# A change to a kernel

A Trainium2 kernel in Tile for eight cores. Each change is traced through the code before it is run; then its result is given, and at the end why.

## The inputs

From the reference program:

~~~python
D_MODEL = 1024
BATCH = 1
SEQ = 1024
DEPTH = 1
N_META = 16
BLOCK_Q = 128
META_PAD = BLOCK_Q - N_META
ATTN_HEADS = 8
HEAD_DIM = 64
ATTN_WIDTH = ATTN_HEADS * HEAD_DIM
CONV_GROUPS = 8
CONV_WIDTH = 512
CONV_K = 3
D_FF = 2816
NORM_EPS = 1e-6
IN_SPLITS = (ATTN_WIDTH, ATTN_WIDTH, ATTN_WIDTH, ATTN_HEADS,
             CONV_WIDTH, CONV_WIDTH, CONV_WIDTH, D_MODEL, D_MODEL)
IN_COLS = ATTN_WIDTH * 3 + ATTN_HEADS + CONV_WIDTH * 3 + D_MODEL * 2
kernel_name = "hybrid_fox_shortconv_macaron_layer"
_drawn_inputs = setup_float32
def setup_float32(seed: int = 0) -> dict:
    key = jax.random.key(0)
    ks = jax.random.split(key, 24)
    nrm = lambda k, shape, scale: jax.random.normal(k, shape, jnp.float32) * scale
    gain = lambda k: 1.0 + 0.05 * jax.random.normal(k, (DEPTH, D_MODEL), jnp.float32)
    return {
        "x": nrm(ks[0], (BATCH, SEQ, D_MODEL), 1.0),
        "meta_tokens": nrm(ks[1], (N_META, D_MODEL), 1.0),
        "w_in": nrm(ks[2], (DEPTH, D_MODEL, IN_COLS), D_MODEL ** -0.5),
        "b_forget": nrm(ks[3], (DEPTH, ATTN_HEADS), 0.1),
        "conv_w": nrm(ks[4], (DEPTH, CONV_K, CONV_WIDTH), CONV_K ** -0.5),
        "w_attn_branch": nrm(ks[5], (DEPTH, ATTN_WIDTH, D_MODEL), ATTN_WIDTH ** -0.5),
        "w_conv_branch": nrm(ks[6], (DEPTH, CONV_WIDTH, D_MODEL), CONV_WIDTH ** -0.5),
        "w_out": nrm(ks[7], (DEPTH, D_MODEL, D_MODEL), D_MODEL ** -0.5),
        "g_ffn1_pre": gain(ks[8]),
        "g_ffn1_post": gain(ks[9]),
        "w_ffn1_in": nrm(ks[10], (DEPTH, D_MODEL, 2 * D_FF), D_MODEL ** -0.5),
        "w_ffn1_out": nrm(ks[11], (DEPTH, D_FF, D_MODEL), D_FF ** -0.5),
        "g_mix_pre": gain(ks[12]),
        "g_mix_post": gain(ks[13]),
        "g_ffn2_pre": gain(ks[14]),
        "g_ffn2_post": gain(ks[15]),
        "w_ffn2_in": nrm(ks[16], (DEPTH, D_MODEL, 2 * D_FF), D_MODEL ** -0.5),
        "w_ffn2_out": nrm(ks[17], (DEPTH, D_FF, D_MODEL), D_FF ** -0.5),
    }
def setup_float32(seed=0):
    import zlib
    import numpy as np
    out = dict(_drawn_inputs(seed))
    spreads = {}
    factors = {'b_forget': 2.966, 'g_ffn2_post': 3.631}
    for name, (base, spread) in spreads.items():
        noise = np.random.default_rng([zlib.crc32(name.encode()), seed]).standard_normal(out[name].shape)
        drawn = base * np.exp(spread * noise) if base else spread * noise
        out[name] = __import__('jax').numpy.asarray(drawn.astype(out[name].dtype))
    for name, factor in factors.items():
        out[name] = (out[name] * factor).astype(out[name].dtype)
    return out
def setup_inputs():
    return {k: jnp.asarray(v).astype(jnp.bfloat16) for k, v in setup_float32(0).items()}
~~~

## The kernel

This version passes the check below. Parts that the changes do not touch are left out, as marked.

~~~python
import numpy as np
import ml_dtypes
import concourse.bass as bass
from concourse import mybir
from concourse.libnrt import PhysicalAddress, get_dma_mask_from_physical, logical_to_physical_core_id
FP = mybir.dt.float32
BF = mybir.dt.bfloat16
I32 = mybir.dt.int32
ACT = mybir.ActivationFunctionType
OP = mybir.AluOpType
AX = mybir.AxisListType
ET = mybir.EngineType
EPS = 1e-6
D = 1024
FH = 1408
NF = 11
T = 272
CHUNKS = ((0, 2), (2, 5), (5, 8), (8, 11))
def input_shard_spec():
    return {}
def _core_table():
    tab = np.zeros((8, 7, 8), np.float32)
# ... lines 23 to 35 left out
def _masks():
    out = np.zeros((4, 128, 4, 128), np.float32)
    q = np.arange(128)
    for m in range(4):
        for j in range(4):
            if j == m:
                out[m, :, j, :] = np.where(q[None, :] <= q[:, None], 0.0, 1e30)
            elif j > m:
                out[m, :, j, :] = 1e30
    return out.reshape(4, 128, 512).astype(ml_dtypes.bfloat16)
def kernel(tc, ins, outs):
    nc = tc.nc
    out_d = outs[0]
    pe, act, dve, pool, sp = nc.tensor, nc.scalar, nc.vector, nc.gpsimd, nc.sync
# ... lines 50 to 52 left out
    ):
        def st(shape, dt, name, tag=None, bufs=1):
            return sb.tile(shape, dt, name=name, tag=tag or name, bufs=bufs)
        def pmm(name, shape=(128, 512), dt=FP):
            return ps.tile(list(shape), dt, name=name, tag="b", bufs=7)
        def pT(name, shape=(128, 512), dt=FP):
            return ps.tile(list(shape), dt, name=name, tag="t", bufs=1)
# ... lines 60 to 67 left out
        xt = [st([128, D], BF, "xa"), st([128, D], BF, "xb"), st([16, D], BF, "xm", "mx2")]
        sp.dma_start(out=xt[0][:], in_=x_d[bass.ds(g * 128, 128), :])
        sp.dma_start(out=xt[2][:], in_=ins["meta_tokens"][:, :])
        ident = st([128, 128], BF, "ident")
        act.dma_start(out=ident[:], in_=ident_d[:, :])
        vecs1 = st([8, 128], BF, "vecs1")
        act.dma_start(out=vecs1[:], in_=ins["g_ffn1_pre"][0].rearrange("(k p) -> k p", p=128))
        act.preload_act_table(ACT.Silu)
        sp.dma_start(out=xt[1][:], in_=x_d[bass.ds(896 - g * 128, 128), :])
        pend, W = {}, {}
        last = [None]
        def mm(*args, **kw):
            last[0] = pe.matmul(*args, **kw)
        def piece(key, shape, tag, src, part=None):
            def go():
                if key not in W:
                    W[key] = st(shape, BF, "_".join(str(i) for i in key) if isinstance(key, tuple) else key, tag)
                t = W[key][:] if part is None else W[key][:, part]
                ins_ = sp.dma_start(out=t, in_=src)
                if last[0] is not None:
                    tc.add_manual_dep(ins_.ins, last[0].ins.name,
                                      mybir.DependencyInfo(mybir.DependencyClass.Sync, mybir.DependencyReason.DATA))
            pend.setdefault(key, []).append(go)
        def load(*keys):
            for k in keys:
                for go in pend.pop(k):
                    go()
        for n, name in ((1, "w_ffn1_in"), (2, "w_ffn2_in")):
            w = ins[name][0].rearrange("(k p) c -> p k c", p=128)
            for c, (lo, hi) in enumerate(CHUNKS):
                for ab in range(2):
                    piece((f"w{n}in", c, ab), [128, 8, 128 * (hi - lo)], f"win{c}{ab}",
                          w[:, :, bass.ds(f * FH + ab * 2816 + lo * 128, 128 * (hi - lo))])
        KCH = {1: CHUNKS, 2: [(i, min(i + 2, NF)) for i in range(0, NF, 2)]}
        KTAG = {1: [f"wout{c}" for c in range(4)], 2: ["wk", "wv", "wq", "wcc", "wci", "wcb"]}
# ... lines 103 to 106 left out
        def wout(n, k):
            c = [i for i, (lo, hi) in enumerate(KCH[n]) if lo <= k < hi][0]
            return W[f"w{n}out", c][:, k - KCH[n][c][0], :]
        WM = ((0, 4), (4, 8), (8, 11))
        for i, (lo, hi) in enumerate(WM):
            piece(("wm", i), [128, hi - lo, 256], ("tg0", "tg1", "mx0")[i],
                  ins["w_ffn1_out"][0][bass.ds(f * FH + lo * 128, 128 * (hi - lo)), bass.ds(g * 256, 256)].rearrange("(k p) c -> p k c", p=128))
        for ph, name, tag in (("f1", "g_ffn1_post", "gb"), ("mx", "g_mix_post", "xa"), ("f2", "g_ffn2_post", "xb")):
# ... lines 115 to 123 left out
        for name, key, tag in (("wba", "w_attn_branch", "wout0"), ("wbc", "w_conv_branch", "wout1")):
            for i, row in ((0, f * 256), (1, 256 - f * 256)):
                piece(name, [128, 4, 512], tag,
                      ins[key][0][bass.ds(row, 256), bass.ds(f * 512, 512)].rearrange("(k p) c -> p k c", p=128), slice(2 * i, 2 * i + 2))
        for i in range(2):
            piece(("wo", i), [128, 2, D], f"wout{2 + i}",
                  ins["w_out"][0][bass.ds(f * 512 + 256 * i, 256), :].rearrange("(k p) c -> p k c", p=128))
        for c in range(4):
            load(("w1in", c, 0), ("w1in", c, 1))
        load(*[("wm", i) for i in range(3)])
        load(*[("w1out", i) for i in range(4)])
        load(("gpost", "f1"))
        vecs = st([22, 128], BF, "vecs")
        for i, n in enumerate(("g_mix_pre", "g_ffn2_pre")):
            sp.dma_start(out=vecs[8 * i:8 * i + 8, :], in_=ins[n][0].rearrange("(k p) -> k p", p=128))
        for j in range(3):
            sp.dma_start(out=vecs[16 + 2 * j:18 + 2 * j, :],
                         in_=ins["conv_w"][0, j, bass.ds(f * 256, 256)].rearrange("(k p) -> k p", p=128))
        load("wf")
        bfb = st([128, 4], BF, "bfb")
        sp.dma_start(out=bfb[:], in_=ins["b_forget"][0:1, bass.ds(f * 4, 4)].to_broadcast([128, 4]))
        tab = st([128, 56], FP, "tab")
        sp.dma_start(out=tab[:], in_=tab_d[bass.ds(pid, 1), :].to_broadcast([128, 56]))
        tri = st([128, 128], FP, "tri")
        sp.dma_start(out=tri[:], in_=tri_d[:, :])
        onesf = st([128, 128], FP, "onesf")
        pool.memset(onesf[:], 1.0)
        warm = st([128, 512], BF, "warm", "hid1")
        dve.memset(warm[:], 0.0)
        h = [st([128, D], FP, "h0"), st([128, D], FP, "h1")]
        OFF, NT = (0, 144, 128), (128, 128, 16)
        CS = (slice(0, 144), slice(144, 272))
        CM = (slice(0, 128), slice(128, 272))
        LO = (0, 16)
        xn = st([128, 8, T], BF, "xn")
        KT = st([67, 8, 4, 128], BF, "KT")
        KM = st([67, 4, 16], BF, "KM")
        VT = st([128, 8, 256], BF, "VT")
        VM = st([16, 256], BF, "VM")
        bsall = [st([128, 8, 4], FP, f"bsall{s}") for s in range(2)]
# ... lines 164 to 175 left out
        ):
            sems = iter(cc.sems)
            def pair_send(dst, src):
                sem = next(sems)
                for arm in tc.SwitchCoreId([ET.Pool], n=128):
                    ph = arm.pa.phys
                    to = PhysicalAddress.from_phys(ph ^ 1)
                    cc.remote_dma(dst, src, remote_sem=sem, pid=to.pnc, routing_id=to.rid,
                                  dma_engine_mask=get_dma_mask_from_physical(ph, ph ^ 1))
                cc.wait_inc(sem, 16, acquire=[dst])
            def bcast(dst, src):
                sem = next(sems)
                inc = cc.remote_dma_broadcast_einops(dst, src, remote_sem=sem, repeat="R p f -> S p R f")
                cc.wait_inc(sem, inc, acquire=[dst])
            def mates(arm):
                r = arm.logical % 8
                base = arm.logical - r
                return r, [logical_to_physical_core_id(base + i, arm.node_id_4, trn_type="TRN2") for i in range(8)]
            def quad_masks(ph, targets):
                taken, res = 0, [0] * len(targets)
                for i in sorted(range(len(targets)), key=lambda i: bin(get_dma_mask_from_physical(ph, targets[i])).count("1")):
                    free = get_dma_mask_from_physical(ph, targets[i]) & ~taken
                    mine = [e for e in range(16) if free >> e & 1][:4]
                    assert len(mine) == 4
                    res[i] = sum(1 << e for e in mine)
                    taken |= res[i]
                return res
            def quad_send(parts, acquire):
                sem = next(sems)
                for arm in tc.SwitchCoreId([ET.Pool], n=512):
                    r, phys = mates(arm)
                    targets = [phys[2 * i + r % 2] for i in range(4)]
                    trs = []
                    for tp, mask in zip(targets, quad_masks(arm.pa.phys, targets)):
                        to = PhysicalAddress.from_phys(tp)
                        pcs = [([s], [bass.Dst(d, rid=to.rid, pnc=to.pnc, write_sem=sem.sem)]) for d, s in parts(r // 2)]
                        trs.append(bass.RemoteDMATransfer(dma_engine_mask=mask, pieces=pcs))
                    cc.remote_dma_fused(trs)
                cc.wait_inc(sem, 16, acquire=acquire)
            waiting = []
            def spawn(delay, gen):
                item = [delay, gen]
                waiting.append(item)
                return item
            def tick():
                for item in list(waiting):
                    if item[0] > 0:
                        item[0] -= 1
                    elif next(item[1], "end") == "end":
                        waiting.remove(item)
            def finish(*items):
                for item in items:
                    if item in waiting:
                        waiting.remove(item)
                        for _ in item[1]:
                            pass
            def bc(v, n):
                return v.unsqueeze(2).to_broadcast([128, v.shape[1], n])
            def kappa(mul):
                return 2 / (0.703952253 ** 3 * mul)
            def rstd(ss, n, mul, name, eng=pool):
                v, a, r = (st([128, 1], FP, f"{i}{name}", f"nw{i}", 3)[0:n, :] for i in "var")
                eng.tensor_scalar(v, ss[0:n, 0:1], EPS * kappa(mul) ** 2, ss[0:n, 1:2], OP.add, OP.add)
                eng.tensor_scalar(r.bitcast(I32), v.bitcast(I32), -0.5, float(0x5F1FFFF9), OP.mult, OP.add)
                eng.tensor_scalar(a, r, r, v, OP.mult, OP.mult)
                eng.tensor_scalar(r, a, -2.38924456, r, OP.add, OP.mult)
                eng.tensor_scalar(a, r, r, v, OP.mult, OP.mult)
                eng.tensor_scalar(r, a, -3 / 0.703952253 ** 2, r, OP.add, OP.mult)
                return r
            HALF = (slice(0, 512), slice(512, 1024))
            def sums(name):
                return st([128, 2], FP, f"ss{name}", "ss", 6)
            def sumsq(ss, src, n, c, mul, name):
                jk = st([128, 512], BF, f"jk{name}{c}", "jk", 2)
                act.activation(jk[0:n, :], src, ACT.Square, scale=kappa(mul) / 32.0, accum_out=ss[0:n, c:c + 1])
            def to_feat(xs, n, s, c, gain, tp):
                k = slice(4 * c, 4 * c + 4)
                for kk in range(4 * c, 4 * c + 4):
                    pe.transpose(tp[:, kk - 4 * c, 0:n], xs[0:n, kk * 128:(kk + 1) * 128], ident[0:n, 0:n])
                dve.tensor_tensor(xn[:, k, OFF[s]:OFF[s] + n], tp[:, :, 0:n], bc(gain[:, k], n), OP.mult)
            def feat_tiles(name):
                return [pmm(f"tp{name}{c}", (128, 4, 128), BF) for c in range(2)]
            def pre_norm(src, s, ss, gain, name):
                n = NT[s]
                r = rstd(ss, n, 1.0, name)
# ... lines 261 to 276 left out
            gv1 = st([128, 8], FP, "gv1")
            ssx = {s: sums(f"x{s}") for s in (0, 2, 1)}
            xs0 = {s: st([128, D], BF, f"xsx{s}", ("xs", "xs", "P")[s], 2) for s in (0, 2, 1)}
            r0 = {}
            for s in (0, 2, 1):
                pool.memset(ssx[s][:, 1:2], 0.0)
            jkx = st([128, D], BF, "jkx", "mx1")
            act.activation(jkx[:], xt[0][:], ACT.Square, scale=kappa(1.0) / 32.0, accum_out=ssx[0][:, 0:1])
            jkm = st([16, D], BF, "jkm", "PT", 2)
            dve.scalar_tensor_tensor(jkm[:], xt[2][:], kappa(1.0) ** 2 / D, xt[2][:], OP.mult, OP.mult, accum_out=ssx[2][0:16, 0:1])
            act.activation(jkx[:], xt[1][:], ACT.Square, scale=kappa(1.0) / 32.0, accum_out=ssx[1][:, 0:1])
            r0[0] = rstd(ssx[0], 128, 1.0, "x0", dve)
            r0[2] = rstd(ssx[2], 16, 1.0, "x2", pool)
            r0[1] = rstd(ssx[1], 128, 1.0, "x1", pool)
            for c in range(2):
                dve.tensor_scalar(xs0[0][:, HALF[c]], xt[0][:, HALF[c]], r0[0], None, OP.mult)
            dve.tensor_copy(gv1[:], gps[:, 0:8])
            act.mul(xs0[2][0:16, :], xt[2][:], r0[2])
            act.mul(xs0[1][:], xt[1][:], r0[1])
            def in_feat(s):
                tp = feat_tiles(f"x{s}")
                for c in range(2):
                    to_feat(xs0[s], NT[s], s, c, gv1, tp[c])
# ... lines 300 to 302 left out
            def ffn_in(ph, n_, m, s):
                c = [i for i, (lo, hi) in enumerate(CHUNKS) if lo <= m < hi][0]
                o = (m - CHUNKS[c][0]) * 128
                cs = CS[s] if ph == "f1" else slice(OFF[s], OFF[s] + 128)
                n = cs.stop - cs.start
                if m == 0:
                    hid[s] = st([128, NF, n], BF, f"hid{ph}{s}", f"hid{s}")
                pab = pmm(f"ab{ph}{m}{s}")
                for ab in range(2):
                    for k in range(8):
                        mm(pab[:, 256 * ab:256 * ab + n], W[f"w{n_}in", c, ab][:, k, o:o + 128], xn[:, k, cs], start=k == 0, stop=k == 7)
                sil = st([128, 144], BF, f"sil{ph}{m}{s}", "sil", 2)
                act.activation(sil[:, 0:n], pab[:, 0:n], ACT.Silu)
                dve.tensor_tensor(hid[s][:, m, :], sil[:, 0:n], pab[:, 256:256 + n], OP.mult)
            own = {}
            def proj_out(ph, s, c, nk, x, w, scale, tick=None):
                po = pmm(f"po{ph}{s}{c}")
                for k in range(nk):
# ... lines 321 to 324 left out
                if c:
                    dve.tensor_scalar(o[:], po[:], scale, None, OP.mult)
                else:
                    act.mul(o[:], po[:], scale)
                pair_send(rv[ph, s, c][:], o)
                own[s, c] = o
            def ffn_out(ph, n_, s, c, tick=None):
                proj_out(ph, s, c, NF, lambda k: hid[s][:, k, 0:128], lambda k: wout(n_, k), 1.0, tick)
            def post(ph, s, n, src, dst, mul, add, nxt):
                y = st([128, D], BF, f"y{ph}{s}", "P", 2)
                ss = sums(f"{ph}{s}")
                for c in range(2):
                    add(y, c)
                if s == 2:
                    yield
                for c in range(2):
                    sumsq(ss, y[0:n, HALF[c]], n, c, mul, f"{ph}{s}")
                yg = st([128, D], BF, f"yg{ph}{s}", "xs", 2)
                (pool if s == 2 else dve).tensor_tensor(yg[0:n, :], y[0:n, :], W["gpost", ph][0:n, :], OP.mult)
                yield
                r = rstd(ss, n, mul, f"{ph}{s}")
                yield
                if s == 2:
                    pool.tensor_scalar(yg[0:n, :], yg[0:n, :], r, None, OP.mult)
                    pool.tensor_tensor(dst[0:n, :], yg[0:n, :], src[0:n, :], OP.add)
                    yield
                    yield
                else:
                    for c in range(2):
                        dve.scalar_tensor_tensor(dst[:, HALF[c]], yg[0:n, HALF[c]], r, src[:, HALF[c]], OP.mult, OP.add)
                    yield
                if nxt is not None:
                    for c in range(2):
                        sumsq(nxt, dst[:, HALF[c]], n, c, 1.0, f"{ph}{s}n")
                    yield
            def pair_add(ph, s):
                def add(y, c):
                    dve.tensor_tensor(y[:, HALF[c]], own[s, c][:], rv[ph, s, c][:], OP.add)
                return add
            def chain_to(ph, s, src, dst, mul, gain):
                ss = sums(f"{ph}{s}n")
                yield from post(ph, s, 128, src, dst, mul, pair_add(ph, s), ss)
                yield from pre_norm(dst, s, ss, gain, f"{ph}{s}n")
            def meta_chain(gain):
                v = rvm[:].rearrange("p (g f) c -> p f g c", f=2)
                def add(y, c):
                    gs = slice(2 * c, 2 * c + 2)
                    pool.tensor_tensor(y[0:16, HALF[c]].rearrange("p (g c) -> p g c", g=2), v[:, 0, gs], v[:, 1, gs], OP.add)
                hm = st([16, D], BF, "hm", "mx1")
                ss = sums("mn")
                yield from post("f1", 2, 16, xt[2], hm, 0.5, add, ss)
                yield from pre_norm(hm, 2, ss, gain, "mn")
            ffn_in("f1", 1, 0, 0)
            in_feat(1)
            ffn_in("f1", 1, 1, 0)
            for m in range(2):
                ffn_in("f1", 1, m, 1)
            for m in range(2, 5):
                ffn_in("f1", 1, m, 0)
            for m in range(2, 5):
                ffn_in("f1", 1, m, 1)
            for m in range(5, 11):
                ffn_in("f1", 1, m, 0)
            for m in range(5, 7):
                ffn_in("f1", 1, m, 1)
            pm = pmm("pm")
            for k in range(NF):
# ... lines 392 to 395 left out
            for c in range(2):
                ffn_out("f1", 1, 0, c)
            gps2 = pmm("gps2", (128, 1024), BF)
            pe.transpose(gps2[:, 0:22], vecs[:], ident[0:22, 0:22])
            gv = st([128, 22], FP, "gv")
            act.copy(gv[:], gps2[:, 0:22])
            gmx, gf2, cw = gv[:, 0:8], gv[:, 8:16], gv[:, 16:22]
            cm = spawn(1, meta_chain(gmx))
            ca = spawn(3, chain_to("f1", 0, xt[0], h[0], 0.5, gmx))
            load("wk")
            for m in range(7, 11):
                ffn_in("f1", 1, m, 1)
                load(*(("wv", "wq"), ("wcc",), ("wci",), ("wcb", "wga"))[m - 7])
                tick()
            load("wgc")
            for c in range(2):
                ffn_out("f1", 1, 1, c, tick)
                tick()
            finish(ca)
            cb = spawn(4, chain_to("f1", 1, xt[1], h[1], 0.5, gmx))
            Ks = [st([67, 4, 128], BF, f"Ks{s}") for s in range(2)]
            Vs = [st([128, 256], BF, f"Vs{s}") for s in range(2)]
            Qt = [st([67, 4, 128], BF, f"Qt{s}") for s in range(2)]
            for s in range(2):
                pool.memset(Qt[s][64:67, :, :], -1.0)
            msum = st([128, 4], FP, "msum")
            tg = [st([128, 2, 4, 128], BF, f"tg{i}") for i in range(2)]
            ue = [st([128, 2, 130], BF, f"ue{i}") for i in range(2)]
            cbs = [st([128, 256], BF, f"cbs{i}") for i in range(2)]
            um = st([128, 4], BF, "um")
            tails = st([128, 8], BF, "tails")
            def wsum(src, row, n, name):
                tmp = st([128, n, 8], FP, f"wt{name}", "wt", 2)
                dst = st([128, n], FP, f"ws{name}", "ws", 6)
                dve.tensor_tensor(tmp[:], src, tab[:, 8 * row:8 * row + 8].unsqueeze(1).to_broadcast([128, n, 8]), OP.mult)
                dve.tensor_reduce(dst[:], tmp[:], AX.X, OP.add)
                return dst
            def forget(s):
                parts = ((1, 128), (2, 16)) if s else ((0, 128),)
                zp = pmm(f"zp{s}")
                for i, (t, n) in enumerate(parts):
                    for k in range(8):
                        mm(zp[0:n, 4 * i:4 * i + 4], xn[:, k, OFF[t]:OFF[t] + n], W["wf"][:, k, :], start=k == 0, stop=k == 7)
                zs = st([128, 8], FP, f"zs{s}", "zs")
                spl = st([128, 8], FP, f"spl{s}", "spl")
                for i, (t, n) in enumerate(parts):
                    dve.tensor_tensor(zs[0:n, 4 * i:4 * i + 4], zp[0:n, 4 * i:4 * i + 4], bfb[0:n, :], OP.add)
                for i, (t, n) in enumerate(parts):
                    act.activation(spl[0:n, 4 * i:4 * i + 4], zs[0:n, 4 * i:4 * i + 4], ACT.Softplus, scale=-1.0)
                yield
                yield
                cp = pmm(f"cp{s}")
                for i, (t, n) in enumerate(parts):
                    mm(cp[:, 8 * i:8 * i + 4], onesf[0:n, :], spl[0:n, 4 * i:4 * i + 4], start=True, stop=True)
                    mm(cp[0:n, 8 * i + 4:8 * i + 8], tri[0:n, 0:n], spl[0:n, 4 * i:4 * i + 4], start=True, stop=True)
                bss = st([128, 4], FP, f"bss{s}")
                cum = st([128, 8], FP, f"cum{s}", "cum")
                dve.tensor_copy(bss[:], cp[:, 0:4])
                for i, (t, n) in enumerate(parts):
                    dve.tensor_copy(cum[0:n, 4 * i:4 * i + 4], cp[0:n, 8 * i + 4:8 * i + 8])
                if s:
                    dve.tensor_copy(msum[:], cp[:, 8:12])
                bcast(bsall[s][:], bss[:])
                yield
                yield
                yield
                yield
                G = st([128, 8], FP, f"G{s}", "G")
                bsv = [b[:].rearrange("p r h -> p h r") for b in bsall]
                ws_ = [wsum(bsv[i], row, 4, f"g{s}{i}") for i, row in (((0, 1), (1, 2)) if s else ((0, 0),))]
                prev = cum
                for w in ws_:
                    dve.tensor_tensor(G[:, 0:4], prev[:, 0:4], w[:], OP.add)
                    prev = G
                if s:
                    dve.tensor_tensor(G[0:16, 4:8], cum[0:16, 4:8], msum[0:16, :], OP.subtract)
                aug = st([128, 8, 3], BF, f"aug{s}", "aug")
                g1 = st([128, 8], FP, f"g1{s}", "g1")
                for i, (t, n) in enumerate(parts):
                    q = slice(4 * i, 4 * i + 4)
                    dve.tensor_copy(aug[0:n, q, 0], G[0:n, q])
                    dve.tensor_tensor(g1[0:n, q], G[0:n, q], aug[0:n, q, 0], OP.subtract)
                    dve.tensor_copy(aug[0:n, q, 1], g1[0:n, q])
                    dve.tensor_tensor(aug[0:n, q, 2], g1[0:n, q], aug[0:n, q, 1], OP.subtract)
                yield
                for i, (t, n) in enumerate(parts):
                    ap_ = pmm(f"augp{s}{i}")
                    for hh in range(4):
                        mm(ap_[64:67, n * hh:n * hh + n], aug[0:n, 4 * i + hh, :], ident[0:n, 0:n], start=True, stop=True)
                    dst = KM if i else Ks[s]
                    dve.tensor_copy(dst[64:67, :, :], ap_[64:67, 0:4 * n].rearrange("p (h n) -> p h n", h=4))
                blk = (lambda gg: gg) if s == 0 else (lambda gg: 7 - gg)
                quad_send(lambda gg: [(KT[:, blk(gg)], Ks[s][:]), (VT[:, blk(gg), :], Vs[s][:])],
                          [KT[:, 0:4], VT[:, 0:4]] if s == 0 else [KT[:, 4:8], VT[:, 4:8]])
            def proj(name, w, m, cs):
                p = pmm(name)
                n = cs.stop - cs.start
                for k in range(8):
                    mm(p[:, 0:n], w[:, k, m * 128:(m + 1) * 128], xn[:, k, cs], start=k == 0, stop=k == 7)
                return p
            def k_unit(s, m):
                kp = proj(f"kp{s}{m}", W["wk"], m, CM[s])
                for hh in range(2):
                    eng = act.copy if hh else dve.tensor_copy
                    eng(Ks[s][0:64, 2 * m + hh, :], kp[64 * hh:64 * hh + 64, LO[s]:LO[s] + 128])
                    if s:
                        eng(KM[0:64, 2 * m + hh, :], kp[64 * hh:64 * hh + 64, 0:16])
            def v_unit(t):
                vp = pmm(f"vp{t}")
                n = NT[t]
                for k in range(8):
                    mm(vp[0:n, 0:256], xn[:, k, OFF[t]:OFF[t] + n], W["wv"][:, k, :], start=k == 0, stop=k == 7)
                act.copy((Vs + [VM])[t][:], vp[0:n, 0:256])
            def q_unit(s, m):
                qp = proj(f"qp{s}{m}", W["wq"], m, slice(OFF[s], OFF[s] + 128))
                for hh in range(2):
                    if hh:
                        act.mul(Qt[s][0:64, 2 * m + hh, :], qp[64 * hh:64 * hh + 64, 0:128], -0.125)
                    else:
                        dve.tensor_scalar(Qt[s][0:64, 2 * m + hh, :], qp[64 * hh:64 * hh + 64, 0:128], -0.125, None, OP.mult)
# ... lines 516 to 529 left out
            def gate_unit(s, i, m):
                gp = proj(f"gp{i}{m}{s}", (W["wga"], W["wgc"])[i], m, slice(OFF[s], OFF[s] + 128))
                act.activation(tg[i][:, s, m, :], gp[:, 0:128], ACT.Tanh, scale=0.5)
            zc = st([128, 2, 2, 128], BF, "zc")
            def conv_out():
                tv = tlall[:].rearrange("p r (s x) -> p s x r", s=2)
                ha = wsum(tv[:, 0], 3, 4, "ta")
                wm_ = st([128, 4], FP, "wmt")
                dve.tensor_tensor(wm_[:], um[:], tab[:, 48:49].to_broadcast([128, 4]), OP.mult)
                dve.tensor_tensor(ha[:], ha[:], wm_[:], OP.add)
                hb = wsum(tv[:, 0], 4, 4, "tb0")
                hb2 = wsum(tv[:, 1], 5, 4, "tb1")
                dve.tensor_tensor(hb[:], hb[:], hb2[:], OP.add)
                for i in range(2):
                    dve.tensor_copy(ue[i][:, 0, 0:2], ha[:, 2 * i:2 * i + 2])
                    dve.tensor_copy(ue[i][:, 1, 0:2], hb[:, 2 * i:2 * i + 2])
                yield
                for i in range(2):
                    cy = st([128, 2, 128], BF, f"cy{i}", "cy", 2)
                    dve.tensor_scalar(cy[:], ue[i][:, :, 0:128], cw[:, i:i + 1], None, OP.mult)
                    dve.scalar_tensor_tensor(cy[:], ue[i][:, :, 1:129], cw[:, 2 + i:3 + i], cy[:], OP.mult, OP.add)
                    dve.scalar_tensor_tensor(cy[:], ue[i][:, :, 2:130], cw[:, 4 + i:5 + i], cy[:], OP.mult, OP.add)
                    dve.tensor_tensor(zc[:, :, i, :], cy[:], cbs[i][:].rearrange("p (b n) -> p b n", b=2), OP.mult)
                    yield
                pair_send(zcr[:], zc)
            def mix_proj(s, loads):
                fg = spawn(0, forget(s))
                tick()
                units = [lambda m=m: k_unit(s, m) for m in range(2)] + [lambda: v_unit(s)]
                if s:
                    units.append(lambda: v_unit(2))
                units += [lambda m=m: q_unit(s, m) for m in range(2)] + [lambda i=i: conv_unit(s, i) for i in range(2)]
                for i, u in enumerate(units):
                    load(*loads.get(i, ()))
                    u()
                    tick()
                return fg
            fa = mix_proj(0, {2: [("w2in", 0, 0)], 4: [("w2in", 0, 1)], 6: [("w2in", 1, 0)]})
            for i in range(2):
                for m in range(4):
                    gate_unit(0, i, m)
                    if m == 1:
                        load((("w2in", 1, 1), "maskA")[i])
                    tick()
            load("maskB")
            finish(fa, cb, cm)
            fb = mix_proj(1, {0: ["wba"], 2: ["wbc"], 4: [("wo", 0)], 6: [("wo", 1)]})
            load(("gpost", "mx"), ("gpost", "f2"))
            bcast(tlall[:], tails[:])
            co = spawn(4, conv_out())
            ms, m0, lsum, P, oz, opp = {}, {}, {}, {}, {}, {}
            def meta_scores(b):
                mp = pmm(f"mp{b}")
                for hh in range(4):
                    mm(mp[:, 16 * hh:16 * hh + 16], Qt[b][:, hh, :], KM[:, hh, :], start=True, stop=True)
                ms[b] = st([128, 4, 16], FP, f"ms{b}")
                act.copy(ms[b][:], mp[:, 0:64].rearrange("p (u k) -> p u k", u=4))
                m0[b] = st([128, 4], FP, f"m0{b}")
                dve.tensor_reduce(m0[b][:], ms[b][:], AX.X, OP.min)
                lsum[b] = st([128, 4, 3], FP, f"lsum{b}")
                oz[b] = st([128, 2, 128], BF, f"oz{b}")
            def att_s(b, hh):
                nb = 4 + 4 * b
                u = f"{b}{hh}"
                S = [pmm(f"S{u}{q}") for q in range(1 + b)]
                mq = st([128, 2], FP, f"mq{u}", "mq", 2)
                for q in range(1 + b):
                    masked = q == b
                    mm(S[q][:], Qt[b][:, hh, :], KT[:, 4 * q:4 * q + 4, hh, :], start=True, stop=not masked)
                    if masked:
                        mm(S[q][:], ident[:], W["mask" + "AB"[b]][:], start=False, stop=True)
                    dve.tensor_reduce(mq[:, q:q + 1], S[q][:], AX.X, OP.min)
                nm, ri = (st([128, 1], FP, f"{i}{u}", i, 2) for i in ("nm", "ri"))
                dve.tensor_scalar(nm[:], mq[:, 0:1], m0[b][:, hh:hh + 1], mq[:, b:b + 1], OP.min, OP.min)
                p = st([128, 128 * nb + 16], BF, f"P{u}", "P", 2)
                for q in range(1 + b):
                    act.activation(p[:, 512 * q:512 * q + 512], S[q][:], ACT.Exp, bias=nm[:], scale=-1.0, accum_out=lsum[b][:, hh, q + 1:q + 2])
                act.activation(p[:, 128 * nb:128 * nb + 16], ms[b][:, hh, :], ACT.Exp, bias=nm[:], scale=-1.0, accum_out=lsum[b][:, hh, 0:1])
                P[b, hh] = p, ri
            def att_n(b, hh):
                p, ri = P[b, hh]
                ls = lsum[b][:, hh, :]
                if b:
                    dve.tensor_scalar(ri[:], ls[:, 0:1], ls[:, 1:2], ls[:, 2:3], OP.add, OP.add)
                else:
                    dve.tensor_tensor(ri[:], ls[:, 0:1], ls[:, 1:2], OP.add)
                dve.reciprocal(ri[:], ri[:])
                dve.tensor_scalar(p[:], p[:], ri[:], None, OP.mult)
            def att_t(b, hh):
                nb = 4 + 4 * b
                u = f"{b}{hh}"
                p = P[b, hh][0]
                pt = st([128, 9, 128], BF, f"PT{u}", "PT", 2)
                for q in range(1 + b):
                    tp = pmm(f"ptp{u}{q}", (128, 8, 128), BF)
                    for j in range(4):
                        last[0] = pe.transpose(tp[:, j, :], p[:, (4 * q + j) * 128:(4 * q + j + 1) * 128], ident[:])
                    if q == 0:
                        pe.transpose(tp[0:16, 4, :], p[:, 128 * nb:128 * nb + 16], ident[:])
                    eng = dve.tensor_copy if q == b else act.copy
                    eng(pt[:, 4 * q:4 * q + 4, :], tp[:, 0:4, :])
                    if q == 0:
                        act.copy(pt[0:16, 8, :], tp[0:16, 4, :])
                if hh % 2 == 0:
                    opp[b] = pT(f"op{u}")
                at = opp[b][64 * (hh % 2):64 * (hh % 2) + 64, 0:128]
                for kb in range(nb):
                    mm(at, VT[:, kb, hh * 64:(hh + 1) * 64], pt[:, kb, :], start=kb == 0, stop=False)
                mm(at, VM[:, hh * 64:(hh + 1) * 64], pt[0:16, 8, :], start=False, stop=True)
                if hh % 2:
                    act.copy(oz[b][:, hh // 2, :], opp[b][:, 0:128])
            mxt = {}
            def branch(b):
                br = [pmm(f"br{b}{i}") for i in range(2)]
                for i, w in enumerate((W["wba"], W["wbc"])):
                    for m in range(4):
                        for k in range(4):
                            if i:
                                src = zc[:, b, k, :] if k < 2 else zcr[:, b, k - 2, :]
                            else:
                                src = oz[b][:, k, :] if k < 2 else ozr[b][:, k - 2, :]
                            mm(br[i][:, 128 * m:128 * m + 128], w[:, k, m * 128:(m + 1) * 128], src,
                                      start=k == 0, stop=k == 3)
                mx = [st([128, 512], BF if i == 2 else FP, f"mx{i}{b}", f"mx{i}") for i in range(3)]
                for i in range(2):
                    dve.scalar_tensor_tensor(mx[i][:], tg[i][:, b].rearrange("p m n -> p (m n)"), 1.0,
                                             br[i][:], OP.add, OP.mult)
                dve.tensor_tensor(mx[2][:], mx[0][:], mx[1][:], OP.add)
                mxt[b] = mx[2]
            def w_out(b):
                for c in range(2):
                    proj_out("mx", b, c, 4, lambda k: mxt[b][:, k * 128:(k + 1) * 128], lambda k: W["wo", k // 2][:, k % 2, :], 0.5)
            finish(fa)
            meta_scores(0)
            att_s(0, 0)
            att_s(0, 1)
            att_n(0, 0)
            load(("w2out", 0), ("w2out", 1))
            tick()
            att_s(0, 2)
            att_n(0, 1)
            att_t(0, 0)
            tick()
            att_s(0, 3)
            att_n(0, 2)
            att_t(0, 1)
            load(("w2out", 2))
            tick()
            finish(fb)
            meta_scores(1)
            att_s(1, 0)
            att_n(0, 3)
            att_t(0, 2)
            tick()
            att_t(0, 3)
            pair_send(ozr[0][:], oz[0])
            load(("w2out", 3))
            att_s(1, 1)
            att_n(1, 0)
            tick()
            finish(co)
            att_t(1, 0)
            load(("w2out", 4))
            att_s(1, 2)
            att_n(1, 1)
            att_t(1, 1)
            load(("w2out", 5))
            branch(0)
            att_s(1, 3)
            att_n(1, 2)
            w_out(0)
            cA = spawn(2, chain_to("mx", 0, h[0], h[0], 1.0, gf2))
            att_t(1, 2)
            load(("w2in", 2, 0))
            tick()
            att_n(1, 3)
            att_t(1, 3)
            pair_send(ozr[1][:], oz[1])
            tick()
            for i in range(2):
                for m in range(4):
                    gate_unit(1, i, m)
                    tick()
                if i == 0:
                    load(("w2in", 2, 1))
            branch(1)
            load(("w2in", 3, 0))
            finish(cA)
            ffn_in("f2", 2, 0, 0)
            w_out(1)
            cB = spawn(4, chain_to("mx", 1, h[1], h[1], 1.0, gf2))
            for m in range(1, NF):
                ffn_in("f2", 2, m, 0)
                if m == 1:
                    load(("w2in", 3, 1))
                tick()
            for c in range(2):
                ffn_out("f2", 2, 0, c)
                tick()
            finish(cB)
            def send_out(b):
                o = st([128, D], BF, f"otok{b}", f"mx{b}")
                yield from post("f2", b, 128, h[b], o, 0.5, pair_add("f2", b), None)
                sem = next(sems)
                for arm in tc.SwitchCoreId([ET.Pool, ET.SP], n=512):
                    r, phys = mates(arm)
                    to = PhysicalAddress.from_phys(phys[0])
                    gg, half = r // 2, slice(64 * (r % 2), 64 * (r % 2) + 64)
                    blk = gg if b == 0 else 7 - gg
                    cc.remote_dma(outbuf[half, blk, :], o[half, :], remote_sem=sem, pid=to.pnc, routing_id=to.rid,
                                  dma_engine_mask=quad_masks(arm.pa.phys, [phys[0]])[0])
                    if r == 0:
                        cc.wait_inc(sem, 4 * 8, acquire=[outbuf[:, 4 * b:4 * b + 4, :]])
                        sp.dma_start(out=out_d[0][512 * b:512 * b + 512, :].rearrange("(b p) c -> p b c", p=128),
                                     in_=outbuf[:, 4 * b:4 * b + 4, :])
            oA = spawn(4, send_out(0))
            for m in range(NF):
                ffn_in("f2", 2, m, 1)
                tick()
            for c in range(2):
                ffn_out("f2", 2, 1, c)
            finish(oA)
            for _ in send_out(1):
                pass
~~~

## The check

Each version is built for the chip and then run in the instruction-level simulator with its race detector on. The run must end, and the outputs must be finite and agree with the reference within bounds. A version can fail by a data race, a semaphore race, a deadlock, NaN or inf, wrong values, a read of memory that it has not written, or a refusal by the build. The simulator fills memory that was never written with NaN and refuses most reads of bytes that still belong to an earlier tile. Tile gives a tile its slot at its first write; tiles of one tag take their slots in the order in which the code first writes them, while other ready work may be reordered; a deadlock over slots is found when the kernel is built.

## Change 1, to the kernel above

~~~diff
--- before.py
+++ after.py
@@ -83,8 +83,14 @@
                 if key not in W:
                     W[key] = st(shape, BF, "_".join(str(i) for i in key) if isinstance(key, tuple) else key, tag)
                 t = W[key][:] if part is None else W[key][:, part]
-                ins_ = sp.dma_start(out=t, in_=src)
-                if last[0] is not None:
+                if last[0] is None:
+                    sp.dma_start(out=t, in_=src)
+                    return
+                n = t.shape[1] if len(t.shape) == 3 else 1
+                step = max(1, n * 1024 // max(1024, int(np.prod(t.shape[1:]))))
+                for lo in range(0, n, step):
+                    k = slice(lo, min(lo + step, n)) if n > 1 else slice(None)
+                    ins_ = sp.dma_start(out=t[:, k], in_=src[:, k])
                     tc.add_manual_dep(ins_.ins, last[0].ins.name,
                                       mybir.DependencyInfo(mybir.DependencyClass.Sync, mybir.DependencyReason.DATA))
             pend.setdefault(key, []).append(go)
@@ -139,7 +145,7 @@
         for j in range(3):
             sp.dma_start(out=vecs[16 + 2 * j:18 + 2 * j, :],
                          in_=ins["conv_w"][0, j, bass.ds(f * 256, 256)].rearrange("(k p) -> k p", p=128))
-        load("wf")
+        load("wf", "wk", "wv")
         bfb = st([128, 4], BF, "bfb")
         sp.dma_start(out=bfb[:], in_=ins["b_forget"][0:1, bass.ds(f * 4, 4)].to_broadcast([128, 4]))
         tab = st([128, 56], FP, "tab")
@@ -213,8 +219,8 @@
                     cc.remote_dma_fused(trs)
                 cc.wait_inc(sem, 16, acquire=acquire)
             waiting = []
-            def spawn(delay, gen):
-                item = [delay, gen]
+            def spawn(delay, gen, stride=1):
+                item = [delay, gen, stride]
                 waiting.append(item)
                 return item
             def tick():
@@ -223,6 +229,8 @@
                         item[0] -= 1
                     elif next(item[1], "end") == "end":
                         waiting.remove(item)
+                    else:
+                        item[0] = item[2] - 1
             def finish(*items):
                 for item in items:
                     if item in waiting:
@@ -233,7 +241,7 @@
                 return v.unsqueeze(2).to_broadcast([128, v.shape[1], n])
             def kappa(mul):
                 return 2 / (0.703952253 ** 3 * mul)
-            def rstd(ss, n, mul, name, eng=pool):
+            def rstd(ss, n, mul, name, eng=dve):
                 v, a, r = (st([128, 1], FP, f"{i}{name}", f"nw{i}", 3)[0:n, :] for i in "var")
                 eng.tensor_scalar(v, ss[0:n, 0:1], EPS * kappa(mul) ** 2, ss[0:n, 1:2], OP.add, OP.add)
                 eng.tensor_scalar(r.bitcast(I32), v.bitcast(I32), -0.5, float(0x5F1FFFF9), OP.mult, OP.add)
@@ -285,7 +293,7 @@
             jkm = st([16, D], BF, "jkm", "PT", 2)
             dve.scalar_tensor_tensor(jkm[:], xt[2][:], kappa(1.0) ** 2 / D, xt[2][:], OP.mult, OP.mult, accum_out=ssx[2][0:16, 0:1])
             act.activation(jkx[:], xt[1][:], ACT.Square, scale=kappa(1.0) / 32.0, accum_out=ssx[1][:, 0:1])
-            r0[0] = rstd(ssx[0], 128, 1.0, "x0", dve)
+            r0[0] = rstd(ssx[0], 128, 1.0, "x0")
             r0[2] = rstd(ssx[2], 16, 1.0, "x2", pool)
             r0[1] = rstd(ssx[1], 128, 1.0, "x1", pool)
             for c in range(2):
@@ -335,24 +343,16 @@
                 ss = sums(f"{ph}{s}")
                 for c in range(2):
                     add(y, c)
-                if s == 2:
-                    yield
                 for c in range(2):
                     sumsq(ss, y[0:n, HALF[c]], n, c, mul, f"{ph}{s}")
                 yg = st([128, D], BF, f"yg{ph}{s}", "xs", 2)
-                (pool if s == 2 else dve).tensor_tensor(yg[0:n, :], y[0:n, :], W["gpost", ph][0:n, :], OP.mult)
+                dve.tensor_tensor(yg[0:n, :], y[0:n, :], W["gpost", ph][0:n, :], OP.mult)
                 yield
                 r = rstd(ss, n, mul, f"{ph}{s}")
                 yield
-                if s == 2:
-                    pool.tensor_scalar(yg[0:n, :], yg[0:n, :], r, None, OP.mult)
-                    pool.tensor_tensor(dst[0:n, :], yg[0:n, :], src[0:n, :], OP.add)
-                    yield
-                    yield
-                else:
-                    for c in range(2):
-                        dve.scalar_tensor_tensor(dst[:, HALF[c]], yg[0:n, HALF[c]], r, src[:, HALF[c]], OP.mult, OP.add)
-                    yield
+                for c in range(2):
+                    dve.scalar_tensor_tensor(dst[0:n, HALF[c]], yg[0:n, HALF[c]], r, src[0:n, HALF[c]], OP.mult, OP.add)
+                yield
                 if nxt is not None:
                     for c in range(2):
                         sumsq(nxt, dst[:, HALF[c]], n, c, 1.0, f"{ph}{s}n")
@@ -369,7 +369,7 @@
                 v = rvm[:].rearrange("p (g f) c -> p f g c", f=2)
                 def add(y, c):
                     gs = slice(2 * c, 2 * c + 2)
-                    pool.tensor_tensor(y[0:16, HALF[c]].rearrange("p (g c) -> p g c", g=2), v[:, 0, gs], v[:, 1, gs], OP.add)
+                    dve.tensor_tensor(y[0:16, HALF[c]].rearrange("p (g c) -> p g c", g=2), v[:, 0, gs], v[:, 1, gs], OP.add)
                 hm = st([16, D], BF, "hm", "mx1")
                 ss = sums("mn")
                 yield from post("f1", 2, 16, xt[2], hm, 0.5, add, ss)
@@ -400,19 +400,17 @@
             gv = st([128, 22], FP, "gv")
             act.copy(gv[:], gps2[:, 0:22])
             gmx, gf2, cw = gv[:, 0:8], gv[:, 8:16], gv[:, 16:22]
-            cm = spawn(1, meta_chain(gmx))
-            ca = spawn(3, chain_to("f1", 0, xt[0], h[0], 0.5, gmx))
-            load("wk")
+            cm = spawn(0, meta_chain(gmx))
+            ca = spawn(2, chain_to("f1", 0, xt[0], h[0], 0.5, gmx))
             for m in range(7, 11):
                 ffn_in("f1", 1, m, 1)
-                load(*(("wv", "wq"), ("wcc",), ("wci",), ("wcb", "wga"))[m - 7])
+                load(*(("wq",), ("wcc",), ("wci",), ("wcb",))[m - 7])
                 tick()
-            load("wgc")
             for c in range(2):
                 ffn_out("f1", 1, 1, c, tick)
                 tick()
-            finish(ca)
-            cb = spawn(4, chain_to("f1", 1, xt[1], h[1], 0.5, gmx))
+            finish(cm, ca)
+            cb = spawn(4, chain_to("f1", 1, xt[1], h[1], 0.5, gmx), 2)
             Ks = [st([67, 4, 128], BF, f"Ks{s}") for s in range(2)]
             Vs = [st([128, 256], BF, f"Vs{s}") for s in range(2)]
             Qt = [st([67, 4, 128], BF, f"Qt{s}") for s in range(2)]
@@ -442,8 +440,8 @@
                     dve.tensor_tensor(zs[0:n, 4 * i:4 * i + 4], zp[0:n, 4 * i:4 * i + 4], bfb[0:n, :], OP.add)
                 for i, (t, n) in enumerate(parts):
                     act.activation(spl[0:n, 4 * i:4 * i + 4], zs[0:n, 4 * i:4 * i + 4], ACT.Softplus, scale=-1.0)
-                yield
-                yield
+                for _ in range(4):
+                    yield
                 cp = pmm(f"cp{s}")
                 for i, (t, n) in enumerate(parts):
                     mm(cp[:, 8 * i:8 * i + 4], onesf[0:n, :], spl[0:n, 4 * i:4 * i + 4], start=True, stop=True)
@@ -456,10 +454,8 @@
                 if s:
                     dve.tensor_copy(msum[:], cp[:, 8:12])
                 bcast(bsall[s][:], bss[:])
-                yield
-                yield
-                yield
-                yield
+                for _ in range(5):
+                    yield
                 G = st([128, 8], FP, f"G{s}", "G")
                 bsv = [b[:].rearrange("p r h -> p h r") for b in bsall]
                 ws_ = [wsum(bsv[i], row, 4, f"g{s}{i}") for i, row in (((0, 1), (1, 2)) if s else ((0, 0),))]
@@ -477,7 +473,8 @@
                     dve.tensor_tensor(g1[0:n, q], G[0:n, q], aug[0:n, q, 0], OP.subtract)
                     dve.tensor_copy(aug[0:n, q, 1], g1[0:n, q])
                     dve.tensor_tensor(aug[0:n, q, 2], g1[0:n, q], aug[0:n, q, 1], OP.subtract)
-                yield
+                for _ in range(3):
+                    yield
                 for i, (t, n) in enumerate(parts):
                     ap_ = pmm(f"augp{s}{i}")
                     for hh in range(4):
@@ -564,17 +561,16 @@
                     u()
                     tick()
                 return fg
-            fa = mix_proj(0, {2: [("w2in", 0, 0)], 4: [("w2in", 0, 1)], 6: [("w2in", 1, 0)]})
+            fa = mix_proj(0, {0: ["wga"], 2: ["wgc"], 6: ["maskA", "maskB"]})
             for i in range(2):
                 for m in range(4):
                     gate_unit(0, i, m)
                     if m == 1:
-                        load((("w2in", 1, 1), "maskA")[i])
+                        load(("w2in", 0, i))
                     tick()
-            load("maskB")
-            finish(fa, cb, cm)
-            fb = mix_proj(1, {0: ["wba"], 2: ["wbc"], 4: [("wo", 0)], 6: [("wo", 1)]})
-            load(("gpost", "mx"), ("gpost", "f2"))
+            finish(fa, cb)
+            fb = mix_proj(1, {0: ["wba"], 2: ["wbc"], 4: [("wo", 0)], 6: [("wo", 1)], 7: [("gpost", "mx"), ("gpost", "f2")]})
+            load(("w2in", 1, 0))
             bcast(tlall[:], tails[:])
             co = spawn(4, conv_out())
             ms, m0, lsum, P, oz, opp = {}, {}, {}, {}, {}, {}
@@ -664,7 +660,7 @@
             att_s(0, 0)
             att_s(0, 1)
             att_n(0, 0)
-            load(("w2out", 0), ("w2out", 1))
+            load(("w2in", 1, 1))
             tick()
             att_s(0, 2)
             att_n(0, 1)
@@ -673,7 +669,7 @@
             att_s(0, 3)
             att_n(0, 2)
             att_t(0, 1)
-            load(("w2out", 2))
+            load(("w2out", 0))
             tick()
             finish(fb)
             meta_scores(1)
@@ -683,24 +679,24 @@
             tick()
             att_t(0, 3)
             pair_send(ozr[0][:], oz[0])
-            load(("w2out", 3))
+            load(("w2out", 1))
             att_s(1, 1)
             att_n(1, 0)
             tick()
             finish(co)
             att_t(1, 0)
-            load(("w2out", 4))
+            load(("w2out", 2))
             att_s(1, 2)
             att_n(1, 1)
             att_t(1, 1)
-            load(("w2out", 5))
+            load(("w2in", 2, 0))
             branch(0)
             att_s(1, 3)
             att_n(1, 2)
             w_out(0)
             cA = spawn(2, chain_to("mx", 0, h[0], h[0], 1.0, gf2))
             att_t(1, 2)
-            load(("w2in", 2, 0))
+            load(("w2in", 2, 1))
             tick()
             att_n(1, 3)
             att_t(1, 3)
@@ -710,8 +706,6 @@
                 for m in range(4):
                     gate_unit(1, i, m)
                     tick()
-                if i == 0:
-                    load(("w2in", 2, 1))
             branch(1)
             load(("w2in", 3, 0))
             finish(cA)
@@ -720,8 +714,8 @@
             cB = spawn(4, chain_to("mx", 1, h[1], h[1], 1.0, gf2))
             for m in range(1, NF):
                 ffn_in("f2", 2, m, 0)
-                if m == 1:
-                    load(("w2in", 3, 1))
+                if m in (1, 3, 5, 7):
+                    load((("w2in", 3, 1), ("w2out", 3), ("w2out", 4), ("w2out", 5))[m // 2])
                 tick()
             for c in range(2):
                 ffn_out("f2", 2, 0, c)
@@ -742,7 +736,7 @@
                         cc.wait_inc(sem, 4 * 8, acquire=[outbuf[:, 4 * b:4 * b + 4, :]])
                         sp.dma_start(out=out_d[0][512 * b:512 * b + 512, :].rearrange("(b p) c -> p b c", p=128),
                                      in_=outbuf[:, 4 * b:4 * b + 4, :])
-            oA = spawn(4, send_out(0))
+            oA = spawn(2, send_out(0))
             for m in range(NF):
                 ffn_in("f2", 2, m, 1)
                 tick()
~~~

### Trace

1. Hunks in order.
- `piece`: the DMA goes out whole while `last[0] is None`; afterwards it is cut along dim 1, each slice with its own Sync edge.
- `load("wf", "wk", "wv")`: tags wk and wv are written earlier.
- `spawn`/`tick`: a third field, `stride`.
- `rstd`: the default engine becomes dve; `r0[0]` drops its explicit dve.
- `post`: the meta branch goes; `dst[0:n]`, `src[0:n]`, all on dve, fewer yields.
- `meta_chain`: the add over `rvm` moves to dve.
- Spawns: cm 0, ca 2, cb 4 with stride 2; `finish(cm, ca)` comes earlier; wga and wgc leave this region.
- `forget`: yields 2/4/1 become 4/5/3.
- Loads move: wga, wgc, masks, gpost, w2in, w2out (tags wk to wcb, win*, xa, xb).
- `oA`: delay 4 becomes 2.

2. Slicing arithmetic. For `w2in` chunk 0, `[128, 8, 256]`: n = 8, the product is 2048, step = 8192 // 2048 = 4, giving slices 0:4 and 4:8. For `[128, 8, 384]`: 8192 // 3072 = 2, four slices. For `wo`, `[128, 2, 1024]`: 2048 // 2048 = 1, two slices. For `wba` with `part`, t is `[128, 2, 512]`: 2048 // 1024 = 2, one slice. For a 2-D tile n = 1 and `k = slice(None)`, so one full DMA. A last slice such as 6:8 ends at n by `min(lo + step, n)`. Each range covers dim 1 with no gap or overlap. The source has the same dims `p k c` where printed, so `src[:, k]` picks the same k. Every byte the whole DMA wrote is still written.

3. Does the early return lose an edge? The old code added the edge only if `last[0] is not None`, so nothing is lost. The edge goes from a DMA to an earlier matmul, never to a later instruction.

4. Early wk and wv. Who holds those tags before? `KTAG[2]` gives them to `w2out` later, and no printed earlier tile names them. `w2out 0` (tag wk) is now loaded after `att_t(0, 1)`; the last wk reader, `k_unit(1, 1)`, is in `mix_proj(1)`, earlier in the code. The lines that declare the wk pieces are left out, but the `pend` key exists because the passing code loads it once, and `pend.pop` is still called once per key.

5. Is every key loaded once and before its reader? `wq` at m=7, `wcc` 8, `wci` 9, `wcb` 10, all before `mix_proj(0)`. wga at unit 0 and wgc at unit 2, before `gate_unit(0, ...)`. maskA and maskB at unit 6, before `att_s`. `("w2in", 0, i)` in the gates, (1,0) after `mix_proj(1)`, (1,1) after `att_n(0, 0)`, (2,0), (2,1), (3,0) before `ffn_in("f2", 2, 0, 0)`. At m = 1, 3, 5, 7 index `m // 2` = 0..3 gives (3,1), w2out 3, 4, 5. Chunk 3 serves m ≥ 8, and w2out is read after the loop. w2out 0, 1, 2 land during attention. For s=1 there are 2+1+1+2+2 = 8 units, so `loads` key 7 is reached and both gpost keys go out.

6. Slots behind moved loads. gpost mx takes xa, whose last reader is `ca` (`src` = xt[0]), finished by `finish(cm, ca)`. gpost f2 takes xb, read by `cb`, finished by `finish(fa, cb)`. Can `("w2in", 2, 0)` and `(2, 1)`, now before `att_s(1, 3)` and the s=1 gates, meet a mask or wga in the same tag? The tags of those tiles are left out. Should they share, the new DMA waits for a release after all readers; those readers are PE matmuls whose weights, masks and KT were issued earlier. Behind the DMA on SP stand only later w2in, w2out and output DMAs, none needed by those matmuls. A delay at most, no cycle.

7. `tick` by hand. Stride 1: after a step `item[0]` = 0, as before. cb: delays 4, 3, 2, 1 are counted off, a step at the fifth tick, then `item[0]` = 1, so a step every second tick. `finish` uses only `item[1]` and drains the rest. cb is drained before `mix_proj(1)` reads `xn[:, k, 144:272]`.

8. xn ranges. cm writes columns 128:144 and ca 0:128 while `ffn_in("f1", 1, m, 1)` reads `CS[1]` = 144:272: disjoint. The f1 s=0 reads (0:144) come earlier in code and Tile orders the overwrite behind them. cm now ends before `mix_proj(0)`, earlier than before, so every reader of the meta columns gets them.

9. `post` for s=2 on dve. `y[0:16]` is written by the add, then Square reads `y[0:n]`, `yg[0:n]` is formed, r is `[16, 1]`, and `hm[0:16]` is written from `yg[0:16]`, `xt[2][0:16]`. All operands are SBUF and start at partition 0, so the Trainium skill's VectorE rule about two SBUF inputs starting in different quadrants is kept. `sumsq(nxt, dst[:, ...])` has 16 rows of `hm`. The yield lost before sumsq is only placement in the code; the data edge y → Square stays.

10. The wait that went with Pool: `rvm` was read on Pool. Does dve see it? The send of `rvm` lies in left-out lines. The printed receivers all pass what arrives in `acquire=`, and `pair_add` on dve reads `rv` through it; Tile carries that write to any engine. What acquires `rvm` is not shown and carries the residual risk.

11. `rstd` on dve: the bitcast seed and the two refinements already ran on dve for `x0`, with the same dtypes. The Trainium skill says VectorE converts integers to fp32; the seed's rounding near 1.6e9 is about 128 units in the last place of the bits, negligible for a seed. Tags nw* have 3 slots; no held tile needs a later one.

12. Slots of xs and P (2 each). Writes in order: yg2, yg0, then later tiles. yg2 is released by the `hm` operations, yg0 by the h[0] operations; neither depends on a later tile of the tag. y0 waits for xs0[1], released by `in_feat(1)`. `pre_norm` is partly left out, but its reads follow `post`. The seven "b" tiles: an open `po` is passed by two feature tiles, those of `ca`, below seven.

13. `forget` has 12 yields, so quad_send comes at the 13th step. s=0: 10 ticks in `mix_proj(0)`, then the 13th falls in the gate loop, after `v_unit(0)` and `k_unit`. s=1: 11 ticks, then two, the 13th after `att_t(0, 0)`, before `meta_scores(1)` reads `KM[64:67]`. `cum`, `G`, `spl` with one slot: fa is drained before fb starts. Between bcast (step 5) and `wsum` (step 10) the acquire still orders `bsall`.

14. Semaphores: every send still takes its own `next(sems)` and the count of sends is unchanged; all cores trace the same order. `oA` ends by its sixth tick instead of its eighth, still before the s=1 `ffn_out`, so its semaphore keeps its place. own[0, c] was set by the f2 `ffn_out` before `oA` starts.

15. Forecast: no step reached a fault. The riskiest new access is the dve read of `rvm`, closed by the acquire form of the receive waits as far as printed; next comes the early slot request for win20 and win21, closed because nothing behind it on SP feeds the old readers. A pass is expected.

Verdict before the run: it passes the check (chance of passing: 82 in 100).

### Result

The version read memory that it had not written, or went out of bounds.

~~~text
concourse.bass_interp.WorkerFailure: Worker process crashed during simulation: 1 (exit code 1), 2 (exit code 1), 3 (exit code 1), 4 (exit code 1), 5 (exit code 1), 6 (exit code 1), 7 (exit code 1), 8 (exit code 1)
Worker 1 raised RuntimeError: Attempt to read data for sbuf tensor KM_171 (id: 40) accessed memory that's partially uninitialized
(The other workers' errors are in this exception's `raised`, and on stderr.)
~~~

## Trying a fix

Worker 1 reports a read of KM with part of it never written; all eight workers crash. `k_unit(1, m)` writes `KM[0:64]`. `KM[64:67]` comes only from the last copy loop of `forget(1)`. The change raises that generator's yields from 2+4+1=7 to 4+5+3=12, so the copy moves from step 8 to step 13. `mix_proj(1)` gives eleven steps: one tick before its eight units, one after each, and one more inside each of the two `conv_unit` calls. Then `finish(fa)` drains nothing of `fb`, and `meta_scores(0)` multiplies by `KM[:, hh, :]`, all 67 partitions. Step 13 of the trace checked only `meta_scores(1)`. This repair drains `fb` before the first reader, for block 0 as well. Moving `finish(fb)` there keeps the new spacing inside `mix_proj`; `att_s(0, ...)` needs no such move, since `fa` has already filled its keys.

~~~diff
--- before.py
+++ after.py
@@ -656,5 +656,5 @@
                 for c in range(2):
                     proj_out("mx", b, c, 4, lambda k: mxt[b][:, k * 128:(k + 1) * 128], lambda k: W["wo", k // 2][:, k % 2, :], 0.5)
-            finish(fa)
+            finish(fb)
             meta_scores(0)
             att_s(0, 0)
@@ -672,5 +672,4 @@
             load(("w2out", 0))
             tick()
-            finish(fb)
             meta_scores(1)
             att_s(1, 0)
~~~

The two steps that `fb` still owes after `mix_proj(1)` now run before `meta_scores(0)`, so all 67 partitions of `KM` are written first. The number of sends is unchanged, and every core takes its semaphores in the same order. The two `augp` tiles are released by their copies before the score tiles need slots. The remaining risk is a second fault behind this one, in the left-out receive of `rvm` or in the shared tags of the moved loads. Chance of passing: 83 in 100.

The patched version passed the check.

The patched version passes, so `KM` is whole at its first read and no second fault showed; it was not run on a chip. The patch cures the fault but orders more than the read needs: it also draws block 1's `quad_send` ahead of `meta_scores(0)`, giving up the two ticks of spacing there. Only rows 64:67 of `KM` were wanted, and those need `cum` and `msum`, so placing them earlier inside `forget(1)` would serve too.

## Why change 1 failed

Tile takes its dependencies from code order: a read traced before a write cannot wait for it, and the write is ordered after the read. The message and the code bear this out. The passing kernel had 2 + 4 + 1 = 7 yields, so the write was traced at the 8th step, within the eleven ticks of `mix_proj(1)`. A chip would be harmed too: rows with old bytes would enter the meta scores of block 0.

The trace in hindsight. Step 13 went wrong. It counted correctly (13 steps, eleven ticks, two more), but closed on "before `meta_scores(1)` reads `KM[64:67]`", as if `KM` were first read by the call with its own index. `meta_scores(b)` indexes `Qt[b]` but takes `KM[:, hh, :]` for either b. Listing every reader of the tile written by `dst = KM if i else Ks[s]` would have shown this before the run.

Step 15 then ranked the dve read of `rvm` and the slots of win20 and win21 as the riskiest places; the patched version passes with both as the change left them. Step 6 also places `("w2in", 2, 1)` too early if both loads are meant to stand before `att_s(1, 3)`: `("w2in", 2, 0)` stands before that call, `("w2in", 2, 1)` after it and before the s=1 gates. No fault came of this. Step 12 names the wrong tile: `("xs", "xs", "P")[s]` gives `xs0[1]` the tag xs and `xs0[2]` the tag P, so among the printed tiles `y0` waits for `xs0[2]`, not for `xs0[1]`. No fault came of this either. The slice arithmetic of step 2 and the sixth tick of step 14 recount correctly.

To carry over. When yields are added to a generator driven by ticks, recount the tick at which each of its writes is traced, and compare it with the first reader of every tile it writes, including readers called for another block index.
